# A change to a kernel

A Trainium2 kernel in raw Bass. Each change is traced through the code before it is run; then its result is given, and at the end why.

## The inputs

From the reference program:

~~~python
D_MODEL = 1024
BATCH = 1
SEQ = 512
DEPTH = 1
DEC_BATCH = 8
DEC_SEQ = 4
PAST_LEN = 2048
PAGE_SIZE = 128
N_HEADS = 8
HEAD_DIM = 64
D_ATTN = N_HEADS * HEAD_DIM
MOBA_BLOCK = 256
MOBA_TOPK = 3
Q_BLOCK = 128
N_GROUPS = 8
D_SGU = 512
GROUP_DIM = D_SGU // N_GROUPS
CHUNK = 128
N_BUCKETS = 32
MAX_DISTANCE = 128
EPS = 1e-6
LN_EPS = 1e-5
SPLIT_POINTS = (D_ATTN, 2 * D_ATTN, 3 * D_ATTN, 4 * D_ATTN, 4 * D_ATTN + D_SGU, 4 * D_ATTN + 2 * D_SGU, 4 * D_ATTN + 3 * D_SGU, 4 * D_ATTN + 3 * D_SGU + D_MODEL)
D_IN_PROJ = 4 * D_ATTN + 3 * D_SGU + 2 * D_MODEL
kernel_name = 'hybrid_moba_gmlp_decode_step'
_drawn_inputs = setup_inputs
def setup_inputs(seed: int = 0) -> dict:
    key = jax.random.key(seed)
    ks = jax.random.split(key, 18)
    n_pages = PAST_LEN // PAGE_SIZE
    n_used = DEC_BATCH * n_pages
    n_phys = (5 * n_used) // 4
    nrm = jax.random.normal
    f32 = jnp.float32
    x_prompt = nrm(ks[0], (BATCH, SEQ, D_MODEL), f32)
    x_sample = nrm(ks[1], (DEC_BATCH, DEC_SEQ, D_MODEL), f32)
    cache_k = nrm(ks[2], (DEPTH, n_phys, PAGE_SIZE, N_HEADS, HEAD_DIM), f32)
    cache_v = nrm(ks[3], (DEPTH, n_phys, PAGE_SIZE, N_HEADS, HEAD_DIM), f32)
    page_table = jax.random.permutation(ks[4], n_phys)[:n_used].reshape(DEC_BATCH, n_pages).astype(jnp.int32)
    rel_bias = 0.5 * nrm(ks[5], (N_BUCKETS, N_HEADS), f32)
    norm_g = 1.0 + 0.1 * nrm(ks[6], (DEPTH, D_MODEL), f32)
    w_in = nrm(ks[7], (DEPTH, D_MODEL, D_IN_PROJ), f32) * D_MODEL ** -0.5
    sgu_ln_g = 1.0 + 0.1 * nrm(ks[8], (DEPTH, D_SGU), f32)
    sgu_ln_b = 0.02 * nrm(ks[9], (DEPTH, D_SGU), f32)
    w_s = nrm(ks[10], (DEPTH, N_GROUPS, CHUNK, CHUNK), f32) * CHUNK ** -0.5
    b_s = 1.0 + 0.1 * nrm(ks[11], (DEPTH, N_GROUPS, CHUNK), f32)
    w_pa = nrm(ks[12], (DEPTH, D_ATTN, D_MODEL), f32) * D_ATTN ** -0.5
    w_pb = nrm(ks[13], (DEPTH, D_SGU, D_MODEL), f32) * D_SGU ** -0.5
    w_o = nrm(ks[14], (DEPTH, D_MODEL, D_MODEL), f32) * D_MODEL ** -0.5
    final_norm_g = 1.0 + 0.1 * nrm(ks[15], (D_MODEL,), f32)
    return {'x_prompt': x_prompt, 'x_sample': x_sample, 'cache_k': cache_k, 'cache_v': cache_v,
            'page_table': page_table, 'rel_bias': rel_bias, 'norm_g': norm_g, 'w_in': w_in,
            'sgu_ln_g': sgu_ln_g, 'sgu_ln_b': sgu_ln_b, 'w_s': w_s, 'b_s': b_s,
            'w_pa': w_pa, 'w_pb': w_pb, 'w_o': w_o, 'final_norm_g': final_norm_g}
def setup_inputs(seed=0):
    import zlib
    import numpy as np
    out = dict(_drawn_inputs(seed))
    spreads = {}
    factors = {'cache_k': 3.185, 'cache_v': 2.94, 'sgu_ln_b': 2.893, 'b_s': 2.74}
    for name, (base, spread) in spreads.items():
        noise = np.random.default_rng([zlib.crc32(name.encode()), seed]).standard_normal(out[name].shape)
        drawn = base * np.exp(spread * noise) if base else spread * noise
        out[name] = jnp.asarray(drawn.astype(out[name].dtype))
    for name, factor in factors.items():
        out[name] = (out[name] * factor).astype(out[name].dtype)
    return out
~~~

## The kernel

This version passes the check below. Parts that the changes do not touch are left out, as marked.

~~~python
import math
from contextlib import ExitStack
import numpy as np
import concourse.bass as bass
from concourse import mybir
F32 = mybir.dt.float32
F32R = mybir.dt.float32r
I32 = mybir.dt.int32
ALU = mybir.AluOpType
ACT = mybir.ActivationFunctionType
AX = mybir.AxisListType
P = 128
DM = 1024
SEQ = 512
NB = 8
TD = 4
NSR = NB * TD
ROWS = SEQ + NSR
HALF = ROWS // 2
KC = DM // P
NH = 8
HD = 64
DA = NH * HD
PAIRS = DA // P
# ... lines 25 to 29 left out
NBUCK = 32
# ... lines 31 to 37 left out
VLEN = 384
KR = 5
VR_ = 4
KB = 6
N_QKV = 12
T_GA, T_GMA, T_GV, T_GU, T_GB, T_GMB, T_PB, T_PA, T_WO = 12, 16, 24, 28, 32, 36, 44, 48, 52
# ... lines 44 to 46 left out
GA, GB, GMA, GU, GV, GMB = 0, 4, 8, 16, 20, 16
PIECES = [(2 * i, 2 * i + 1) for i in range(6)] + [(12,), (13,), (14,), (15,)]
# ... lines 49 to 67 left out
I_E15, I_ELOC, I_EVEC, I_VMASK, I_LOCM = 0, 512, 640, 1024, 1408
I_COLS = 1664
# ... lines 70 to 95 left out
def matmuls_before(n):
    if n <= T_PB:
        return 2 * n
    return 2 * T_PB + 4 * min(n - T_PB, 8) + 2 * max(n - T_WO, 0)
# ... lines 100 to 110 left out
def build(nc, x_p, x_s, cache_k, cache_v, page_table, rel_bias, norm_g, w_in, ln_g, ln_b, w_s, b_s, w_pa, w_pb,
          w_o, fin_g, cst, ini, sgc, y_p, y_s, k_p, v_p, k_s, v_s, sgu_s):
    with ExitStack() as ctx:
# ... lines 114 to 124 left out
        XH = sb("XH", [P, KC, ROWS], F32R)
        XL = sb("XL", [P, KC, ROWS], F32R)
        WRAW = sb("WRAW", [P, 2, KC, 2 * P])
        WH = sb("WH", [P, 2, KC, P], F32R)
        WL = sb("WL", [P, 2, KC, P], F32R)
# ... lines 130 to 133 left out
        VRAW = sb("VRAW", [P, VR_, DA])
        qk_at = top[0]
        QT = sb("QT", [P, PAIRS, ROWS])
        KTS = sb("KTS", [P, PAIRS, ROWS])
# ... lines 138 to 142 left out
        G = sb("G", [P, 24, ROWS])
# ... lines 144 to 147 left out
        LOCS = sb("LOCS", [32, NB, 32])
        B15 = at("B15", [P, P], F32, top[0] - 4 * NB * 32)[96:128, :]
        VS = sb("VS", [P, DA])
# ... lines 151 to 172 left out
        LMX0 = sb("LMX0", [P, NB])
        LMX = sb("LMX", [P, NB])
# ... lines 175 to 177 left out
        NHALF = sb("NHALF", [P, 1])
# ... lines 179 to 182 left out
        XR = at("XR", [P, 5, DM], F32, o); o += 5 * DM * 4
        GBC = at("GBC", [P, DM], F32, o); o += DM * 4
        JUNK = at("JUNK", [P, DM], F32, o); o += DM * 4
        INI = at("INI", [NBUCK, I_COLS], F32, o); o += I_COLS * 4
        TAB = at("TAB", [NBUCK, NH], F32, o); o += NH * 4
        TB = at("TB", [NBUCK, TD, P], F32, o); o += TD * P * 4
        VEC = at("VEC", [NH, VLEN], F32, o); o += VLEN * 4
        GROW = at("GROW", [1, DM], F32, o); o += DM * 4
        ONE = at("ONE", [1, P], F32, o); o += P * 4
        assert o <= g_at + 24 * ROWS * 4
        RS = at("RS", [P, 4, 4, P], F32, g_at + GB * ROWS * 4)
        VT = at("VT", [P, 2, ROWS], F32, g_at + GMA * ROWS * 4)
# ... lines 195 to 199 left out
        VEX = at("VEX", [P, 8, DA], F32, o)
        VN = at("VN", [P, 4, DA], F32, o); o += 4 * DA * 4
        VNS = at("VNS", [NSR, DA], F32, o); o += DA * 4
        WSR = at("WSR", [P, NH, P], F32, o); o += NH * P * 4
        TZ = at("TZ", [P, 2, PAIRS, P], F32, o - NH * P * 4)
        WST = at("WST", [P, NH, P], F32, o); o += NH * P * 4
        WSB = at("WSB", [NSR, NH, NSR], F32, o); o += NH * NSR * 4
# ... lines 207 to 210 left out
        BST = at("BST", [P, 2, 8], F32, o); o += 64
        assert o <= g_at, (o, g_at)
        MH = at("MH", [P, KC, ROWS], F32R, mh_at)
        ML = at("ML", [P, KC, ROWS], F32R, kv_at)
        assert kv_at + 4 * KC * ROWS <= v_at
        FX = [at(f"FX{r}", [P, DM], F32, (x_at + 8704 + 4096 * r) if r < 2 else (x_at + 17408 + 8704 + 4096 * (r - 2)) if r < 4 else v_at)
              for r in range(5)]
        FG = at("FG", [P, DM], F32, v_at + 4096)
        FJ = at("FJ", [P, DM], F32, g_at + GB * ROWS * 4)
        FT = 16
# ... lines 221 to 226 stand in the diff
        vec_d = nc.dram_tensor("vec_scratch", [NH, VLEN], F32, kind="Internal").ap()
        x_ld = [sem(f"x_ld{r}") for r in range(5)]
        id_ld, cst_ld, ini_ld, pt_ld, g_ld, w0_ld = (sem(n) for n in ("id_ld", "cst_ld", "ini_ld", "pt_ld", "g_ld", "w0_ld"))
        gbc_pe, gbc_ok = sem("gbc_pe"), sem("gbc_ok")
        w_ld = [sem("w_ld0"), sem("w_ld1")]
        k_ld = [sem(f"k_ld{i}") for i in range(KR)]
        v_ld = [sem(f"v_ld{i}") for i in range(VR_ + 8)]
        zero_ok, ss_ok, ms_ok, rstd_ok, xn_ok = sem("zero_ok"), sem("ss_ok"), sem("ms_ok"), sem("rstd_ok"), sem("xn_ok")
        xt_pe, xt_hi, xt_lo = sem("xt_pe"), sem("xt_hi"), sem("xt_lo")
        tb_ok, tab_pe, tab_ok, vec_st, tph_ld = sem("tb_ok"), sem("tab_pe"), sem("tab_ok"), sem("vec_st"), sem("tph_ld")
        w_hi, w_lo, pj = sem("w_hi"), sem("w_lo"), sem("pj")
        pj_ev = [sem("pj_ev0"), sem("pj_ev1")]
# ... lines 239 to 257 left out
        def wait(eng, s, v):
            if v > 0:
                eng.wait_ge(s, v)
# ... lines 261 to 270 left out
        def _(sp):
            def load_w(m):
                wait(sp, w_lo, 2 * m - 2)
                slot = m % 2
                if 2 * m >= T_WO:
                    c = (m - T_WO // 2) * 2 * P
                    sp.dma_start(WRAW[:, slot], w_o[0, :, c:c + 2 * P].rearrange("(k p) n -> p k n", p=P)).then_inc(w_ld[slot], 16)
                elif 2 * m >= T_PB:
                    src = w_pb if 2 * m < T_PA else w_pa
                    for x in range(2):
                        c = m % 2 * 4 * P + x * 2 * P
                        sp.dma_start(WRAW[:, slot, 4 * x:4 * x + 4, :],
                                     src[0, :, c:c + 2 * P].rearrange("(k p) n -> p k n", p=P)).then_inc(w_ld[slot], 16)
                else:
                    c = COLUMN[2 * m] * P
# ... lines 286 to 293 stand in the diff
            c = COLUMN[0] * P
            sp.dma_start(WRAW[:, 0, :, 0:P], w_in[0, :, c:c + P].rearrange("(k p) n -> p k n", p=P)).then_inc(w0_ld, 16)
            load_x(3)
            sp.dma_start(XR[0:NSR, 4, :], x_s.rearrange("b t d -> (b t) d")).then_inc(x_ld[4], 16)
            sp.dma_start(WRAW[:, 0, :, P:2 * P], w_in[0, :, c + P:c + 2 * P].rearrange("(k p) n -> p k n", p=P)).then_inc(w_ld[0], 16)
            load_w(1)
            sp.dma_start(INI[:], ini).then_inc(ini_ld, 16)
            sp.dma_start(TAB[:], rel_bias).then_inc(ini_ld, 16)
            sp.dma_start(CST[:, P:], cst[:, P:]).then_inc(cst_ld, 16)
            sp.dma_start(PTB[:], page_table.rearrange("(a b) n -> a (b n)", a=1)).then_inc(pt_ld, 16)
            k_regs = [sp.alloc_register(f"k_page{j}") for j in range(4)]
            v_regs = [sp.alloc_register(f"v_page{j}") for j in range(4)]
            def load_k(i):
                if i % 4 == 0:
                    sp.load(k_regs, PTB[0:1, i:i + 4])
                wait(sp, kt_pe, i - KR + 1)
                page = sp.snap(k_regs[i % 4], min_val=0, max_val=cache_k.shape[1] - 1)
                sp.dma_start(KRAW[:, i % KR, :], cache_k[0, bass.ds(page, 1)].rearrange("a p h d -> (a p) (h d)")).then_inc(k_ld[i % KR], 16)
            def load_v(i):
                place, _, prior = value_place(i)
                if i % 4 == 0:
                    sp.load(v_regs, PTB[0:1, i:i + 4])
                if prior is not None:
                    sp.wait_ge(pv_pe, prior + 1)
                page = sp.snap(v_regs[i % 4], min_val=0, max_val=cache_v.shape[1] - 1)
                dst = VRAW[:, place, :] if place < VR_ else VEX[:, place - VR_, :]
                sp.dma_start(dst, cache_v[0, bass.ds(page, 1)].rearrange("a p h d -> (a p) (h d)")).then_inc(v_ld[place], 16)
# ... lines 321 to 329 left out
            for t in range(STEPS):
# ... lines 331 to 346 left out
                if t == 134:
                    sp.wait_ge(pj, matmuls_before(T_PB))
                    for r in range(4):
                        sp.dma_start(FX[r][:], x_p[0, r * P:(r + 1) * P, :]).then_inc(fx_ld, 16)
                if t == 84:
# ... lines 352 to 354 left out
                    sp.dma_start(LNG[:], bass.AP(ln_g.tensor, ln_g.offset, [[0, P], [1, DA]])).then_inc(ln_ld, 16)
                    sp.dma_start(LNB[:], bass.AP(ln_b.tensor, ln_b.offset, [[0, P], [1, DA]])).then_inc(ln_ld, 16)
                if t == 92:
                    sp.wait_ge(wsb_ok, 1)
                    for e in range(2):
                        sp.dma_start(BSB[e * HD:(e + 1) * HD], bass.AP(b_s.tensor, b_s.offset + e * P, [[0, HD], [2 * P, PAIRS], [1, P]])).then_inc(bs_ld, 16)
            for m in range(26, N_TILES // 2):
                load_w(m)
                if m == 26:
                    sp.wait_ge(pv_pe, PAGES)
                    sp.dma_start(FX[4][0:NSR, :], x_s.rearrange("b t d -> (b t) d")).then_inc(fx_ld, 16)
                    sp.dma_start(FG[:], bass.AP(fin_g.tensor, fin_g.offset, [[0, P], [1, DM]])).then_inc(fg_ld, 16)
# ... lines 367 to 376 left out
        def _(pe):
            mm = pe.matmul
            def half(n, h, XA=XH, XB=XL):
                if h == 0:
                    pe.wait_ge(w_lo, n + 1)
                wait(pe, pj_ev[h], evictions_before(n))
                cols = slice(h * HALF, (h + 1) * HALF)
                for i in range(KC):
# ... lines 385 to 389 left out
                    for w, x in ((WH, XA), (WH, XB), (WL, XA)):
                        last = mm(BK[h][:, 0:HALF], w[:, n % 2, k, :], x[:, k, cols], start=(i == 0 and w is WH and x is XA),
                                  stop=(i == KC - 1 and w is WL))
                    if i == KC - 1:
                        last.then_inc(pj, 1)
                    yield
            def branch(n, x, h, u, XA, XB):
                if u % 4 == 0:
                    pe.wait_ge(w_lo, n + 1)
                if u < 2:
                    pe.wait_ge(pj_ev[u], T_PB)
# ... lines 401 to 404 left out
                bank = MB[u % 4]
                cols = slice(h * HALF, (h + 1) * HALF)
                for k in range(4):
                    for w, y in ((WH, XA), (WH, XB), (WL, XA)):
                        last = mm(bank[:, 0:HALF], w[:, n % 2, 4 * x + k, :], y[:, k, cols], start=(k == 0 and w is WH and y is XA),
                                  stop=(k == 3 and w is WL))
                    if k == 3:
                        last.then_inc(pj, 1)
                    yield
            def run(g, steps=99):
# ... lines 415 to 436 stand in the diff
                pe.wait_ge(pj_ev[0], n + 1)
                pe.wait_ge(pj_ev[1], n + 1)
                wait(pe, rs_ev, i - 1)
                bp, bs = BK[4 + 2 * (i % 2)], BK[5 + 2 * (i % 2)]
                src = KTS[:, n - 4] if n < 8 else VT[:, n % 2]
# ... lines 442 to 460 stand in the diff
                    for t in range(TD):
                        mm(BK[3][0:32, 0:32], TB[:, t, 0:32], INI[:, I_ELOC + t * 32:I_ELOC + (t + 1) * 32], start=(t == 0), stop=(t == 3))
                    mm(BK[3][0:NH, 64:64 + VLEN], TAB[:], INI[:, I_EVEC:I_EVEC + VLEN], start=True, stop=True).then_inc(tab_pe, 1)
                if n - 1 >= 4:
                    rows(n - 1)
                if n == 9:
                    pe.wait_ge(qc_ok, 4)
                    pe.wait_ge(tab_ok, 1)
                    for b in range(NB):
                        for c in range(PAIRS):
                            last = mm(BK[3][0:32, b * 32:(b + 1) * 32], QC[:, b, c, :], KTS[:, c, SEQ:ROWS], start=(c == 0), stop=(c == PAIRS - 1))
                    last.then_inc(loc_pe, 1)
                if n == N_QKV - 1:
                    pe.wait_ge(loc_ok, 1)
                    pe.wait_ge(cst_ld, 16)
                    mm(BK[2][:, 0:NB], SUM, LMX0[:], start=True, stop=True).then_inc(lmx_pe, 1)
                run(half(n, 1))
            pe.wait_ge(lmx_ok, 1)
            def turn_page(i):
                pe.wait_ge(k_ld[i % KR], 16 * (i // KR + 1))
                if i % 2 == 0:
                    wait(pe, kt_act, i // 2)
# ... lines 483 to 488 left out
                else:
                    wait(pe, kt_dve, i // 2)
                    if i >= 21 and i % 16 == 5:
                        pe.wait_ge(lm_ev, i // 16)
                for c in range(PAIRS):
                    last = pe.transpose(BK[2 + i % 2][:, c * P:(c + 1) * P], KRAW[:, i % KR, c * P:(c + 1) * P], IDN)
                last.then_inc(kt_pe, 1)
            def page_scores(q):
# ... lines 497 to 499 left out
                if x == 0:
                    wait(pe, ex_ok, b)
                for c in range(PAIRS):
                    for j in range(4):
                        last = mm(SCB[32 * j:32 * j + 32, x * P:(x + 1) * P], QC[:, b, c, :], KT[:, (4 * q + j) % KB, c, :],
                                  start=(c == 0), stop=(c == PAIRS - 1))
                last.then_inc(sc_pe, 1)
            def page_values(v):
                b, p = v // NPG, v % NPG
                place, loads, _ = value_place(v)
                vals = VRAW[:, place] if place < VR_ else VEX[:, place - VR_]
                pe.wait_ge(v_ld[place], 16 * loads)
                if p == 0:
                    pe.wait_ge(pt_ev, b + 1)
                    wait(pe, ots_ok, b)
                j, x = p % 4, p // 4
                for c in range(PAIRS):
                    last = mm(OUT[32 * c:32 * c + 32, 0:P], PT[:, x, 32 * j:32 * j + 32], vals[:, c * P:(c + 1) * P],
# ... lines 518 to 530 left out
            def gate_sums(b, t):
                bk = other_bank(t)
                pe.wait_ge(r_ok, b + 1)
                mm(bk[:, 0:24], SUM, R[:], start=True, stop=True).then_inc(gm_pe, 1)
# ... lines 535 to 540 left out
            def turn_local(b, t):
                bk = other_bank(t)
                pe.transpose(bk[0:32, 64:96], SCL[:], IDN[0:32, 0:32])
                mm(bk[:, 0:5], SUM, L2[:], start=True, stop=True, skip_group_check=True).then_inc(lm_pe, 1)
            def turn_out(b, t):
                bk = other_bank(t)
                pe.wait_ge(ots_ok, b + 1)
                pe.wait_ge(pt_ev, min(b + 2, NB))
                pe.transpose(bk[:, 0:P], OTS[:], IDN).then_inc(ot_pe, 1)
            def prompt_scores(i):
# ... lines 551 to 553 left out
                wait(pe, av_ev, i)
# ... lines 555 to 598 left out
            def spatial(r):
                pe.wait_ge(vn_ok, r + 1)
                pe.wait_ge(vr_ev, min(r + 4, 5))
                wait(pe, z_ev, r - 1)
# ... lines 603 to 628 left out
            for t in range(STEPS):
# ... lines 630 to 648 left out
                if t == 139:
                    turn_out(NB - 1, t)
# ... lines 651 to 664 left out
                run(fill, 2)
            run(fill, 999)
            def out_rows(u):
                kk, r = u // 5, u % 5
                n = P if r < 4 else NSR
                wait(pe, h_ok, u - 3)
                for j in range(4):
                    last = pe.transpose(BK[4 + u % 4][0:n, j * P:(j + 1) * P], G[:, FT + 4 * kk + j, r * P:r * P + n], IDN)
# ... lines 673 to 675 left out
            for n in range(T_WO, N_TILES):
                run(half(n, 0, MH, ML))
                second = half(n, 1, MH, ML)
                if n == T_WO + 4:
                    pe.wait_ge(pj_ev[0], evictions_before(n))
                    pe.wait_ge(pj_ev[1], evictions_before(n))
                    for u in range(5):
                        out_rows(u)
                if n == N_TILES - 1:
                    run(second, 4)
                    pe.wait_ge(pj_ev[0], evictions_before(N_TILES))
                    out_rows(5)
                    out_rows(6)
                run(second)
            pe.wait_ge(pj_ev[1], evictions_before(N_TILES))
            for u in range(7, 10):
                out_rows(u)
        @block.scalar
        def _(act):
            def copy(o, i):
                return act.activation(o, i, ACT.Copy)
            def split_hi(n):
                m = n // 2
                if n == 0:
# ... lines 700 to 706 stand in the diff
                act.wait_ge(x_ld[r], 16)
                wait(act, ss_ok, r)
                act.activation(JUNK[0:n], XR[0:n, r, :], ACT.Square, accum_out=SS[0:n, r:r + 1]).then_inc(ss_ok, 1)
            def x_hi(r):
                n = P if r < 4 else NSR
# ... lines 712 to 731 stand in the diff
                        act.wait_ge(xt_lo, 10)
                    if n >= 10:
                        act.wait_ge(rows_pe, n - 5)
                    cols = slice(h * HALF, (h + 1) * HALF)
                    dst = QT[:, n, cols] if n < 4 else KTS[:, n - 4, cols] if n < 8 else VT[:, n % 2, cols]
                    copy(dst, BK[h][:, 0:HALF]).then_inc(pj_ev[h], 1)
                split_hi(n + 2)
            def page_out(i):
                act.wait_ge(kt_pe, i + 1)
                wait(act, sc_pe, (i - KB) // 4 + 1)
                copy(KT[:, i % KB], BK[2][:].rearrange("p (c n) -> p c n", c=PAIRS)).then_inc(kt_act, 1)
            def evict(n, h):
                act.wait_ge(pj, 2 * n + h + 1)
                cols = slice(h * HALF, (h + 1) * HALF)
                src = BK[h][:, 0:HALF]
                if T_GA <= n < T_GMA or T_GB <= n < T_GMB:
                    if T_GB <= n < T_GB + 2 and h == 0:
                        act.wait_ge(ge_dve, 14 + 2 * (n - T_GB))
                    act.activation(TG[:, n % 2, cols], src, ACT.Tanh, scale=0.5).then_inc(tg_ok, 1)
                elif n < T_GV:
# ... lines 752 to 754 left out
                    act.activation(G[:, GMA + n - T_GMA, cols], src, ACT.Tanh, scale=0.5).then_inc(pj_ev[h], 1)
                elif n < T_GU:
                    copy(G[:, GV + n - T_GV, cols], src).then_inc(pj_ev[h], 1)
                elif n < T_GB:
                    copy(G[:, GU + n - T_GU, cols], src).then_inc(pj_ev[h], 1)
                else:
# ... lines 761 to 765 left out
                    act.activation(G[:, GMB + j, cols], src, ACT.Tanh, scale=0.5).then_inc(pj_ev[h], 1)
            def gelu_square(g):
                n = T_GV + g
                src = G[:, (GV if g < 4 else GU) + g % 4]
                act.wait_ge(pj_ev[0], n + 1)
                act.wait_ge(pj_ev[1], n + 1)
                wait(act, ge_dve, 2 * g - 2)
                act.activation(TG[:, g % 2], src, ACT.Square, scale=GELU_S).then_inc(ge_act, 1)
# ... lines 774 to 776 left out
            def exponentials(b):
                act.wait_ge(eb_ok, b + 1)
                wait(act, lm_pe, b)
                wait(act, pt_pe, b)
# ... lines 781 to 783 left out
                act.activation(SCL[:], LOCS[:, b, :], ACT.Exp, bias=NEGM[0:32, :], scale=1.0 / UNIT, accum_out=L2[0:32, 4:5]).then_inc(ex_ok, 1)
            def probs_out(b):
                act.wait_ge(pt_pe, b + 1)
                copy(PT[:], BK[2][:].rearrange("p (x n) -> p x n", x=4)).then_inc(pt_ev, 1)
            def prompt_exp(i):
                n = (i % 4 + 1) * P
                act.wait_ge(pm_ok, i + 1)
                wait(act, at_pe, i)
# ... lines 792 to 794 left out
            def prompt_out(i):
                n = (i % 4 + 1) * P
                act.wait_ge(at_pe, i + 1)
                wait(act, av_pe, i)
                copy(APT[:, 0, 0:n], BK[6][:, 0:n]).then_inc(a0_ok, 1)
            def mix_high(m):
                n, x, h = unit_of(PIECES[m][0])
                j = mix_column(mix_tile(n), x)
                cols = slice(h * HALF, (h + len(PIECES[m])) * HALF)
# ... lines 804 to 806 left out
                copy(MH[:, j, cols], G[:, GMA + j, cols]).then_inc(mx_hi, 1)
            for t in range(STEPS):
# ... lines 809 to 816 left out
                if t % 4 == 0 and t > 128:
                    split_hi(T_PB + 2 + (t - 132) // 4)
# ... lines 819 to 830 left out
                if t == 111:
                    act.wait_ge(yb_ok, 5)
                    copy(YBH[:], G[:, GB:GB + 4, :]).then_inc(ybh_ok, 1)
                if t == 130:
                    act.wait_ge(av_ev, 16)
                    act.wait_ge(pj, matmuls_before(T_PB))
                    copy(XH[:, 0:4, 0:SEQ], G[:, GA:GA + 4, 0:SEQ]).then_inc(yah_ok, 1)
                if t == 141:
                    act.wait_ge(ya_ok, 1)
                    copy(XH[:, 0:4, SEQ:ROWS], G[:, GA:GA + 4, SEQ:ROWS]).then_inc(yah_ok, 1)
            for n in range(T_PA, T_WO):
                split_hi(n + 1)
# ... lines 843 to 847 left out
            def squares_of(r, kk, done):
                n = P if r < 4 else NSR
                act.wait_ge(h_ok, 5 * kk + r + 1)
                wait(act, done, r)
                half = slice(512 * kk, 512 * kk + 512)
                act.activation(FJ[0:n, half], FX[r][0:n, half], ACT.Square, accum_out=SS[0:n, 8 * kk + r:8 * kk + r + 1]).then_inc(done, 1)
            for n in range(T_WO, N_TILES):
                if n + 1 < N_TILES:
                    split_hi(n + 1)
                for h in range(2):
                    if n == N_TILES - 1 and h == 1:
                        squares_of(0, 1, fss_ok)
                    act.wait_ge(pj, matmuls_before(n) + h + 1)
                    copy(G[:, FT + n - T_WO, h * HALF:(h + 1) * HALF], BK[h][:, 0:HALF]).then_inc(pj_ev[h], 1)
# ... lines 862 to 864 left out
                squares_of(r, 1, fss_ok)
        @block.vector
        def _(dve):
            chain = [0]
            def link(ins):
                ins.then_inc(dchain, 1)
                chain[0] += 1
                dve.wait_ge(dchain, chain[0])
            def f32(t):
                return t.bitcast(F32)
# ... lines 875 to 893 stand in the diff
                dve.tensor_scalar(MS[0:n, r:r + 1], SS[0:n, r:r + 1], 1.0 / DM, EPS, ALU.mult, ALU.add).then_inc(ms_ok, 1)
# ... lines 895 to 901 stand in the diff
            def x_lo(r):
                n = P if r < 4 else NSR
                for kk in range(2):
# ... lines 905 to 911 stand in the diff
                normalise(r)
# ... lines 913 to 918 stand in the diff
            x_lo(3)
            x_lo(4)
            dve.wait_ge(ini_ld, 32)
            tab = TAB[:]
            for t in range(TD):
# ... lines 924 to 935 stand in the diff
                dve.wait_ge(rows_pe, i + 1)
                if n < 8:
                    dve.tensor_copy(RS[:, n % 4], bp[:].rearrange("p (r n) -> p r n", r=4))
                    dve.tensor_copy(RSS[:, n % 4], bs[0:NSR, 0:P]).then_inc(rs_ev, 1)
                else:
                    vc = slice((n - 8) * P, (n - 7) * P)
                    dve.tensor_copy(VROW[:, :, vc], bp[:].rearrange("p (r n) -> p r n", r=4))
                    dve.tensor_copy(VS[0:NSR, vc], bs[0:NSR, 0:P]).then_inc(rs_ev, 1)
            for n in range(N_QKV):
                if n < 4:
                    dve.wait_ge(pj_ev[1], n + 1)
                    for e in range(2):
                        rr = slice(e * HD, (e + 1) * HD)
                        last = dve.tensor_copy(QC[rr, :, n, 8 * n + 4 * e:8 * n + 4 * e + 4], QT[rr, n, SEQ:ROWS].rearrange("p (b t) -> p b t", t=TD))
                    last.then_inc(qc_ok, 1)
                if n - 1 >= 4:
                    rows_out(n - 1)
                if n == 10:
                    dve.wait_ge(loc_pe, 1)
                    dve.wait_ge(tab_ok, 1)
                    link(dve.tensor_tensor(LOCS[:], BK[3][0:32, 0:256].rearrange("p (b n) -> p b n", b=NB), LOCS[:], ALU.add))
                    dve.tensor_reduce(LMX0[0:32, :], LOCS[:], AX.X, ALU.max).then_inc(loc_ok, 1)
                if n == N_QKV - 1:
# ... lines 959 to 964 stand in the diff
                dve.tensor_copy(KT[:, i % KB], BK[3][:].rearrange("p (c n) -> p c n", c=PAIRS)).then_inc(kt_dve, 1)
            def silu(n, h):
                k = n - T_GA if n < T_GMA else 4 + n - T_GB
                if n == T_GB and h == 0:
                    dve.wait_ge(rs_st, 16 * 16)
                dve.wait_ge(tg_ok, 2 * k + h + 1)
                cols = slice(h * HALF, (h + 1) * HALF)
                g = (GA + n - T_GA) if n < T_GMA else (GB + n - T_GB)
                dve.scalar_tensor_tensor(out=G[:, g, cols], in0=TG[:, n % 2, cols], scalar=1.0, in1=BK[h][:, 0:HALF], op0=ALU.add,
                                         op1=ALU.mult).then_inc(pj_ev[h], 1)
            def gelu_inner(g):
                src = G[:, (GV if g < 4 else GU) + g % 4]
                dve.wait_ge(ge_act, 2 * g + 1)
                dve.scalar_tensor_tensor(out=TG[:, g % 2], in0=TG[:, g % 2], scalar=1.0, in1=src, op0=ALU.add, op1=ALU.mult).then_inc(ge_dve, 1)
            def gelu_outer(g):
                src = G[:, (GV if g < 4 else GU) + g % 4]
                dve.wait_ge(ge_act, 2 * g + 2)
                dve.scalar_tensor_tensor(out=src, in0=TG[:, g % 2], scalar=1.0, in1=src, op0=ALU.add, op1=ALU.mult).then_inc(ge_dve, 1)
            def gate_product(c):
                dve.wait_ge(pj_ev[0], T_GB + c + 1)
                dve.wait_ge(pj_ev[1], T_GB + c + 1)
                dve.wait_ge(ge_dve, 2 * (4 + c) + 2)
                dve.tensor_tensor(G[:, GB + c], G[:, GB + c], G[:, GU + c], ALU.mult).then_inc(ug_ok, 1)
            def block_sums(b):
                dve.wait_ge(sc_pe, 4 * b + 4)
                sc = SCB[:].rearrange("p (x n) -> p x n", x=4)
                link(dve.tensor_reduce(KP[:, 0, :], sc, AX.X, ALU.add))
                last_page = SCB[96:128, 3 * P:4 * P]
                link(dve.tensor_tensor(last_page, last_page, B15, ALU.add))
                link(dve.tensor_reduce(KP[:, 1, :], sc, AX.X, ALU.max))
                own, pair, kp = CST[:, C_OWN:C_OWN + 4], CST[:, C_PAIR:C_PAIR + 2], KP[:]
                dve.tensor_tensor(R[:, 0:8].rearrange("p (x j) -> p x j", x=4), bass.AP(pair.tensor, pair.offset, [list(pair.ap[0]), [0, 4], [1, 2]]),
                                  bass.AP(kp.tensor, kp.offset, [list(kp.ap[0]), [1, 4], [0, 2]]), ALU.mult)
                dve.tensor_tensor(R[:, 8:24].rearrange("p (x j) -> p x j", x=4), bass.AP(own.tensor, own.offset, [list(own.ap[0]), [0, 4], [1, 4]]),
                                  bass.AP(kp.tensor, kp.offset + 4, [list(kp.ap[0]), [1, 4], [0, 4]]), ALU.mult).then_inc(r_ok, 1)
            def choose(b):
# ... lines 1001 to 1004 left out
                by_m = bass.AP(ga.tensor, ga.offset, [list(ga.ap[0]), [0, 8], [1, 8]])
                by_n = bass.AP(ga.tensor, ga.offset, [list(ga.ap[0]), [1, 8], [0, 8]])
# ... lines 1007 to 1009 left out
                link(dve.tensor_tensor(CM1[:], CM1[:], CM2[:], ALU.add))
                link(dve.tensor_reduce(RANK[:], CM1[:], AX.X, ALU.add))
                link(dve.tensor_scalar(SEL[:], RANK[:], TOPK - 0.5, NEG, ALU.is_ge, ALU.mult))
                dve.tensor_tensor(OWN[:], sel.rearrange("p (x j) -> p x j", x=4), bass.AP(pair.tensor, pair.offset, [list(pair.ap[0]), [0, 4], [1, 2]]), ALU.mult)
                link(dve.tensor_tensor(BMX[:].rearrange("p (n j) -> p n j", n=8), GS[:, 8:24].rearrange("p (n j) -> p n j", n=8),
                                       bass.AP(sel.tensor, sel.offset, [list(sel.ap[0]), [1, 8], [0, 2]]), ALU.add))
                dve.tensor_reduce(OWS[:], OWN[:], AX.X, ALU.add)
                link(dve.tensor_reduce(M1[:], BMX[:], AX.X, ALU.max))
                link(dve.tensor_scalar(NEGM[:], M1[:], LMX[:, b:b + 1], -1.0 / UNIT, ALU.max, ALU.mult))
                dve.tensor_scalar(EB[:], OWS[:], NEGM[:], None, ALU.add).then_inc(eb_ok, 1)
            def local_out(b):
                dve.wait_ge(lm_pe, b + 1)
                dve.tensor_copy(PLT[0:32, :], BK[3][0:32, 64:96])
                dve.tensor_reduce(LT[:], BK[3][:, 0:5], AX.X, ALU.add).then_inc(lm_ev, 1)
# ... lines 1024 to 1028 left out
            def sample_out(b):
                dve.wait_ge(ot_pe, b + 1)
                src = BK[2][:, 0:P]
# ... lines 1032 to 1036 left out
            def prompt_max(i):
# ... lines 1038 to 1042 left out
                for e in range(2):
                    bk = BK[6 + e]
                    bias = TPH[:, 2 * c + e, 0:w]
                    add = dve.tensor_tensor(bk[:, n - w:n], bk[:, n - w:n], bass.AP(bias.tensor, bias.offset + w - 1, [list(bias.ap[0]), [-1, w]]), ALU.add)
# ... lines 1047 to 1057 left out
            def prompt_out(i):
                n = (i % 4 + 1) * P
                dve.wait_ge(at_pe, i + 1)
                wait(dve, av_pe, i)
                dve.tensor_copy(APT[:, 1, 0:n], BK[7][:, 0:n]).then_inc(a1_ok, 1)
            def prompt_gate(i):
                c, y = i // 4, i % 4
                dve.wait_ge(av_pe, i + 1)
                if y == 0:
                    dve.wait_ge(pj_ev[0], T_GA + c + 1)
                    dve.wait_ge(pj_ev[1], T_GA + c + 1)
# ... lines 1069 to 1077 left out
            def mask_sample_mixing():
                dve.wait_ge(wsb_pe, 1)
                dg = SGC[0:32, T_DIAG:T_DIAG + 32]
                dve.tensor_tensor(WSB[:], BK[6][0:32, 0:256].rearrange("p (g n) -> p g n", g=NH),
                                  bass.AP(dg.tensor, dg.offset, [list(dg.ap[0]), [0, NH], [1, 32]]), ALU.mult).then_inc(wsb_ok, 1)
            def norm_rows(r):
                n = P if r < 4 else NSR
                bk = BK[6 + r % 2]
                dst = VN[:, r, :] if r < 4 else VNS[:]
# ... lines 1087 to 1091 left out
                dve.tensor_scalar(MS[0:n, r:r + 1], BST[0:n, 1, 1:2], 4.0 * LN_EPS, None, ALU.add).then_inc(var_ok, 1)
                dve.scalar_tensor_tensor(out=dst, in0=bk[0:n, :], scalar=BST[0:n, 1, 0:1], in1=LNG[0:n], op0=ALU.subtract, op1=ALU.mult).then_inc(vr_ev, 1)
            def norm_scale(r):
                n = P if r < 4 else NSR
                dst = VN[:, r, :] if r < 4 else VNS[:]
                dve.wait_ge(vrs_ok, r + 1)
                dve.wait_ge(vr_ev, r + 1)
                dve.scalar_tensor_tensor(out=dst, in0=dst, scalar=RSTD[0:n, r:r + 1], in1=LNB[0:n], op0=ALU.mult, op1=ALU.add).then_inc(vn_ok, 1)
            def spatial(r):
# ... lines 1101 to 1105 left out
                if r < 4:
                    tz, gb = TZ[:, r % 2], G[:, GB:GB + 4, r * P:(r + 1) * P]
                    dve.tensor_tensor(tz, bk[:].rearrange("p (c n) -> p c n", c=PAIRS), BSB[:], ALU.add).then_inc(z_ev, 1)
                else:
                    tz, gb = TZ[:, 0, :, 0:32], G[:, GB:GB + 4, SEQ:ROWS]
                    bsv = BSB[:, :, 0:TD]
                    dve.tensor_tensor(tz.rearrange("p c (b t) -> p c b t", t=TD), bk[:, 0:128].rearrange("p (c b t) -> p c b t", c=PAIRS, t=TD),
                                      bass.AP(bsv.tensor, bsv.offset, [list(bsv.ap[0]), [P, PAIRS], [0, NB], [1, TD]]), ALU.add).then_inc(z_ev, 1)
                dve.wait_ge(z_ev, r + 1)
                dve.scalar_tensor_tensor(out=gb, in0=tz, scalar=0.5, in1=gb, op0=ALU.mult, op1=ALU.mult).then_inc(yb_ok, 1)
            def mixed_b(e):
                n, x, h = T_PB + e // 4, e % 4 // 2, e % 2
                dve.wait_ge(pj, matmuls_before(T_PB) + e + 1)
                g = G[:, GMB + mix_column(mix_tile(n), x), h * HALF:(h + 1) * HALF]
                dve.scalar_tensor_tensor(out=g, in0=g, scalar=1.0, in1=MB[e % 4][:, 0:HALF], op0=ALU.add, op1=ALU.mult).then_inc(mb_ev[e % 4], 1)
            def mixed_a(m):
                for e in PIECES[m]:
                    n, x, h = unit_of(e)
                    j = mix_column(mix_tile(n), x)
                    dve.wait_ge(pj, matmuls_before(T_PA) + e + 1)
# ... lines 1126 to 1129 left out
                    dve.scalar_tensor_tensor(out=g, in0=g, scalar=1.0, in1=MB[e % 4][:, 0:HALF], op0=ALU.add, op1=ALU.mult).then_inc(mb_ev[e % 4], 1)
# ... lines 1131 to 1133 left out
                cols = slice(h * HALF, (h + len(PIECES[m])) * HALF)
                g = G[:, GMA + j, cols]
                dve.tensor_tensor(g, g, G[:, GMB + j, cols], ALU.add).then_inc(mix_ok, 1)
            def mix_low(m):
                n, x, h = unit_of(PIECES[m][0])
                j = mix_column(mix_tile(n), x)
                cols = slice(h * HALF, (h + len(PIECES[m])) * HALF)
                dve.wait_ge(mx_hi, m + 1)
                dve.tensor_tensor(ML[:, j, cols], G[:, GMA + j, cols], f32(MH[:, j, cols]), ALU.subtract).then_inc(mx_lo, 1)
            for t in range(STEPS):
# ... lines 1144 to 1156 left out
                if t == 140:
                    sample_out(NB - 1)
                    dve.wait_ge(ot_ev, NB)
                    dve.tensor_tensor(G[:, GA:GA + 4, SEQ:ROWS], G[:, GA:GA + 4, SEQ:ROWS], ATS[:], ALU.mult).then_inc(ya_ok, 1)
                if t == 142:
                    dve.wait_ge(yah_ok, 2)
                    dve.tensor_tensor(XL[:, 0:4, SEQ:ROWS], G[:, GA:GA + 4, SEQ:ROWS], f32(XH[:, 0:4, SEQ:ROWS]), ALU.subtract).then_inc(yal_ok, 1)
# ... lines 1164 to 1199 left out
                if t == 111:
                    dve.wait_ge(ybh_ok, 1)
                    dve.tensor_tensor(YBL[:], G[:, GB:GB + 4, :], f32(YBH[:]), ALU.subtract).then_inc(ybl_ok, 1)
                if t == 130:
                    dve.wait_ge(yah_ok, 1)
                    dve.tensor_tensor(XL[:, 0:4, 0:SEQ], G[:, GA:GA + 4, 0:SEQ], f32(XH[:, 0:4, 0:SEQ]), ALU.subtract).then_inc(yal_ok, 1)
# ... lines 1206 to 1208 left out
            for m in range(10):
                mixed_a(m)
                if m < 6 and m % 2 == 0 or m == 6:
                    split_lo(T_PA + m // 2 + 1)
# ... lines 1213 to 1215 left out
            def residual(u):
                kk, r = u // 5, u % 5
# ... lines 1218 to 1221 left out
                hx = FX[r][0:n, 512 * kk:512 * kk + 512]
                dve.scalar_tensor_tensor(out=hx, in0=BK[4 + u % 4][0:n, :], scalar=0.25, in1=hx, op0=ALU.mult, op1=ALU.add).then_inc(h_ok, 1)
            for n in range(T_WO, N_TILES):
                if n + 1 < N_TILES:
                    split_lo(n + 1)
# ... lines 1227 to 1229 left out
            for r in range(5):
                n = P if r < 4 else NSR
                dve.wait_ge(fsa_ok, r + 1)
                dve.tensor_scalar(MS[0:n, 8 + r:9 + r], SS[0:n, r:r + 1], 1.0 / DM, EPS, ALU.mult, ALU.add).then_inc(fma_ok, 1)
            def final_square(r):
# ... lines 1235 to 1237 left out
                dve.scalar_tensor_tensor(out=MS[0:n, r:r + 1], in0=SS[0:n, 8 + r:9 + r], scalar=1.0 / DM, in1=MS[0:n, 8 + r:9 + r], op0=ALU.mult,
                                         op1=ALU.add).then_inc(fms_ok, 1)
# ... lines 1240 to 1256 left out
                final_scale(r)
        @block.gpsimd
        def _(pool):
            def f32(t):
                return t.bitcast(F32)
            def inverse_root(r, ready, done):
                n = P if r < 4 else NSR
                pool.wait_ge(ready, r + 1)
                wait(pool, done, r)
                pool.tensor_tensor(RSTD[0:n, r:r + 1], MS[0:n, r:r + 1], NHALF[0:n], ALU.pow).then_inc(done, 1)
# ... lines 1267 to 1278 stand in the diff
            pool.dma_start(TPH[:], bass.AP(vec_d.tensor, vec_d.offset + 1, [[1, P], [VLEN, NH], [1, 2 * P]])).then_inc(tph_ld, 16)
            for n in range(4, N_QKV):
                pool.wait_ge(rs_ev, n - 4 + 1)
                to_p, to_s = ((k_p, k_s), (v_p, v_s))[n // 4 - 1]
                cols = slice(n % 4 * P, (n % 4 + 1) * P)
                by_rows, by_sample = (RS[:, n % 4], RSS[:, n % 4]) if n < 8 else (VROW[:, :, cols], VS[0:NSR, cols])
                pool.dma_start(to_p[0, 0].rearrange("(r p) h d -> p r (h d)", p=P)[:, :, cols], by_rows).then_inc(rs_st, 16)
                pool.dma_start(to_s[0].rearrange("b t h d -> (b t) (h d)")[:, cols], by_sample).then_inc(rs_st, 16)
            for r in range(5):
                inverse_root(r, var_ok, vrs_ok)
# ... lines 1289 to 1292 left out
_INS = ["x_prompt", "x_sample", "cache_k", "cache_v", "page_table", "rel_bias", "norm_g", "w_in", "sgu_ln_g", "sgu_ln_b",
        "w_s", "b_s", "w_pa", "w_pb", "w_o", "final_norm_g"]
_OUTS = [(1, SEQ, DM), (NB, TD, DM), (1, 1, SEQ, NH, HD), (1, 1, SEQ, NH, HD), (1, NB, TD, NH, HD), (1, NB, TD, NH, HD), (1, NB, TD, DA)]
def kernel(**inputs):
# ... lines 1297 to 1301 left out
    named += list(zip(("constants", "setup_constants", "gating_constants"), constants()))
# ... lines 1303 to 1310 left out
~~~

## The check

Each version is built for the chip and then run in the instruction-level simulator with its race detector on. The run must end, and the outputs must be finite and agree with the reference within bounds. A version can fail by a data race, a semaphore race, a deadlock, NaN or inf, wrong values, a read of memory that it has not written, or a refusal by the build. The simulator fills memory that was never written with NaN and refuses most reads of bytes that still belong to an earlier tile.

## Change 1, to the kernel above

~~~diff
--- before.py
+++ after.py
@@ -221,6 +221,8 @@
         BK = [ctx.enter_context(nc.psum_tensor(f"BK{i}", [P, 512], F32)) for i in range(8)]
         SCB, OUT = BK[4], BK[5]
         MB = [BK[0], BK[1], BK[6], BK[7]]
+        TX = [BK[i] for i in (4, 5, 6, 7, 3, 1, 4, 5, 6, 7)]
+        EARLY = [[BK[0], BK[1]], [BK[2], BK[3]]]
         IDN = CST[:, C_ID:C_ID + P]
         SUM = CST[:, C_SUM:C_SUM + P]
         TRI = CST[:, C_TRI:C_TRI + 64].rearrange("p (n m) -> p n m", n=8)
@@ -286,8 +288,8 @@
                     sp.dma_start(WRAW[:, slot], w_in[0, :, c:c + 2 * P].rearrange("(k p) n -> p k n", p=P)).then_inc(w_ld[slot], 16)
             def load_x(r):
                 sp.dma_start(XR[:, r, :], x_p[0, r * P:(r + 1) * P, :]).then_inc(x_ld[r], 16)
+            sp.dma_start(GROW[:], norm_g).then_inc(g_ld, 16)
             load_x(0)
-            sp.dma_start(GROW[:], norm_g).then_inc(g_ld, 16)
             sp.dma_start(CST[:, 0:P], cst[:, 0:P]).then_inc(id_ld, 16)
             load_x(1)
             load_x(2)
@@ -415,22 +417,26 @@
                 for _ in range(steps):
                     if next(g, 0) == 0:
                         break
+            def warm(count):
+                for _ in range(count):
+                    mm(BK[0][:, 0:256], VS[:, 0:P], VS[:, 0:256], start=True, stop=True)
+            pe.wait_ge(zero_ok, 2)
+            warm(3)
             pe.wait_ge(g_ld, 16)
-            pe.wait_ge(zero_ok, 8)
             for x in range(2):
-                last = mm(BK[6 + x][:], ONE[:], GROW[:, 512 * x:512 * x + 512], start=True, stop=True)
+                last = mm(BK[2 + x][:], ONE[:], GROW[:, 512 * x:512 * x + 512], start=True, stop=True)
             last.then_inc(gbc_pe, 1)
+            warm(4)
             pe.wait_ge(id_ld, 16)
             def turn_x(u):
                 r, kk = u // 2, u % 2
                 n = P if r < 4 else NSR
                 wait(pe, xn_ok, r + 1)
-                wait(pe, xt_lo, u - 3)
-                if u == 2:
-                    pe.wait_ge(gbc_ok, 1)
+                if u >= 6:
+                    pe.wait_ge(xt_lo, u - 5)
                 for j in range(4):
                     k = 4 * kk + j
-                    last = pe.transpose(BK[4 + u % 4][:, j * n:(j + 1) * n], XR[0:n, r, k * P:(k + 1) * P], IDN[0:n, 0:n])
+                    last = pe.transpose(TX[u][:, j * n:(j + 1) * n], XR[0:n, r, k * P:(k + 1) * P], IDN[0:n, 0:n])
                 last.then_inc(xt_pe, 1)
             def rows(n):
                 i = n - 4
@@ -442,19 +448,40 @@
                 for r in range(4):
                     pe.transpose(bp[:, r * P:(r + 1) * P], src[:, r * P:(r + 1) * P], IDN)
                 pe.transpose(bs[0:NSR, 0:P], src[:, SEQ:ROWS], IDN).then_inc(rows_pe, 1)
+            def early(n, h):
+                pe.wait_ge(w_hi, n + 1)
+                cols = slice(h * HALF, (h + 1) * HALF)
+                for w, x in ((WH, XH), (WL, XH), (WH, XL)):
+                    if w is WL:
+                        pe.wait_ge(w_lo, n + 1)
+                    if x is XL and n == 0:
+                        pe.wait_ge(xt_lo, 10 if h else 6)
+                    for k in range(KC):
+                        if w is WH and x is XH and n == 0 and k % 4 == 0:
+                            pe.wait_ge(xt_hi, (9 if h else 5) + k // 4)
+                        last = mm(EARLY[n][h][:, 0:HALF], w[:, n % 2, k, :], x[:, k, cols], start=(k == 0 and w is WH and x is XH),
+                                  stop=(k == KC - 1 and x is XL))
+                        if k == KC - 1 and x is XL:
+                            last.then_inc(pj, 1)
+                        yield
             for u in range(6):
                 turn_x(u)
-            pe.wait_ge(xt_lo, 6)
-            for n in range(N_QKV):
+                if u in (1, 3):
+                    warm(2)
+            run(early(0, 0))
+            first = early(1, 0)
+            run(first, 16)
+            turn_x(6)
+            turn_x(7)
+            run(first)
+            turn_x(8)
+            turn_x(9)
+            run(early(0, 1))
+            run(early(1, 1))
+            for n in range(2, N_QKV):
                 first = half(n, 0)
-                if n == 0:
-                    for u in range(6, 10):
-                        run(first, 2 if u > 7 else 1)
-                        turn_x(u)
                 run(first)
-                if n == 0:
-                    pe.wait_ge(xt_lo, 10)
-                if n == 1:
+                if n == 3:
                     pe.wait_ge(tb_ok, 1)
                     for t in range(TD):
                         mm(BK[2][:, 0:P], TB[:, t, :], INI[:, I_E15 + t * P:I_E15 + (t + 1) * P], start=(t == 0), stop=(t == 3))
@@ -700,7 +727,7 @@
                     act.wait_ge(w0_ld, 16)
                 else:
                     act.wait_ge(w_ld[m % 2], w_need(m))
-                wait(act, pj, matmuls_before(n - 1) if n > 1 else 0)
+                wait(act, pj, 3 if n == 2 else matmuls_before(n - 1) if n > 1 else 0)
                 copy(WH[:, n % 2], WRAW[:, m % 2, :, n % 2 * P:(n % 2 + 1) * P]).then_inc(w_hi, 1)
             def squares(r):
                 n = P if r < 4 else NSR
@@ -712,20 +739,28 @@
                 for kk in range(2):
                     u = 2 * r + kk
                     act.wait_ge(xt_pe, u + 1)
-                    copy(XH[:, 4 * kk:4 * kk + 4, r * P:r * P + n], BK[4 + u % 4][:, 0:4 * n].rearrange("p (k n) -> p k n", k=4)).then_inc(xt_hi, 1)
+                    copy(XH[:, 4 * kk:4 * kk + 4, r * P:r * P + n], TX[u][:, 0:4 * n].rearrange("p (k n) -> p k n", k=4)).then_inc(xt_hi, 1)
             squares(0)
+            act.wait_ge(gbc_pe, 1)
+            copy(GBC[:, 512:DM], BK[3][:]).then_inc(gbc_ok, 1)
             squares(1)
             squares(2)
             x_hi(0)
             split_hi(0)
             x_hi(1)
             x_hi(2)
+            split_hi(1)
             squares(3)
             squares(4)
-            split_hi(1)
             x_hi(3)
             x_hi(4)
-            for n in range(N_QKV):
+            for h in range(2):
+                for n in range(2):
+                    act.wait_ge(pj, 2 * h + n + 1)
+                    copy(QT[:, n, h * HALF:(h + 1) * HALF], EARLY[n][h][:, 0:HALF]).then_inc(pj_ev[h], 1)
+                    if h == 1:
+                        split_hi(n + 2)
+            for n in range(2, N_QKV):
                 for h in range(2):
                     act.wait_ge(pj, 2 * n + h + 1)
                     if n == 8 and h == 0:
@@ -875,19 +910,17 @@
             def split_lo(n):
                 dve.wait_ge(w_hi, n + 1)
                 dve.tensor_tensor(WL[:, n % 2], WRAW[:, n // 2 % 2, :, n % 2 * P:(n % 2 + 1) * P], f32(WH[:, n % 2]), ALU.subtract).then_inc(w_lo, 1)
+            dve.memset(ONE[:], 1.0).then_inc(zero_ok, 1)
+            dve.memset(VS[:], 0.0).then_inc(zero_ok, 1)
+            dve.memset(NHALF[:], -0.5).then_inc(zero_ok, 1)
             dve.memset(TB[:], 0.0).then_inc(zero_ok, 1)
-            dve.memset(NHALF[:], -0.5).then_inc(zero_ok, 1)
             dve.memset(QC[:], 0.0).then_inc(zero_ok, 1)
-            dve.memset(VS[:], 0.0).then_inc(zero_ok, 1)
             dve.memset(PLT[:], 0.0).then_inc(zero_ok, 1)
             dve.memset(L2[:], 0.0).then_inc(zero_ok, 1)
             dve.memset(LMX0[:], 0.0).then_inc(zero_ok, 1)
-            dve.memset(ONE[:], 1.0).then_inc(zero_ok, 1)
             dve.wait_ge(zero_ok, 8)
             dve.wait_ge(gbc_pe, 1)
-            for x in range(2):
-                last = dve.tensor_copy(GBC[:, 512 * x:512 * x + 512], BK[6 + x][:])
-            last.then_inc(gbc_ok, 1)
+            dve.tensor_copy(GBC[:, 0:512], BK[2][:]).then_inc(gbc_ok, 1)
             def mean_square(r):
                 n = P if r < 4 else NSR
                 dve.wait_ge(ss_ok, r + 1)
@@ -895,7 +928,7 @@
             def normalise(r):
                 n = P if r < 4 else NSR
                 if r == 0:
-                    dve.wait_ge(gbc_ok, 1)
+                    dve.wait_ge(gbc_ok, 2)
                 dve.wait_ge(rstd_ok, r + 1)
                 dve.scalar_tensor_tensor(out=XR[0:n, r, :], in0=XR[0:n, r, :], scalar=RSTD[0:n, r:r + 1], in1=GBC[0:n], op0=ALU.mult,
                                          op1=ALU.mult).then_inc(xn_ok, 1)
@@ -905,7 +938,7 @@
                     u = 2 * r + kk
                     dve.wait_ge(xt_hi, u + 1)
                     dst = slice(r * P, r * P + n)
-                    dve.tensor_tensor(XL[:, 4 * kk:4 * kk + 4, dst], BK[4 + u % 4][:, 0:4 * n].rearrange("p (k n) -> p k n", k=4),
+                    dve.tensor_tensor(XL[:, 4 * kk:4 * kk + 4, dst], TX[u][:, 0:4 * n].rearrange("p (k n) -> p k n", k=4),
                                       f32(XH[:, 4 * kk:4 * kk + 4, dst]), ALU.subtract).then_inc(xt_lo, 1)
             for r in range(3):
                 mean_square(r)
@@ -913,6 +946,8 @@
             x_lo(0)
             x_lo(1)
             x_lo(2)
+            dve.wait_ge(w_lo, 1)
+            split_lo(1)
             for r in range(3, 5):
                 mean_square(r)
                 normalise(r)
@@ -924,12 +959,6 @@
                 last = dve.tensor_copy(TB[:, t, t:t + 125:4].rearrange("p (g h) -> p g h", g=4),
                                        bass.AP(tab.tensor, tab.offset, [list(tab.ap[0]), [0, 4], [1, NH]]))
             last.then_inc(tb_ok, 1)
-            dve.wait_ge(tab_pe, 1)
-            dve.tensor_copy(B15, BK[2][96:128, 0:P])
-            src = BK[3][0:32, 0:32]
-            dve.tensor_tensor(LOCS[:], bass.AP(src.tensor, src.offset, [list(src.ap[0]), [0, NB], [1, 32]]),
-                              INI[:, I_LOCM:I_LOCM + 256].rearrange("p (b n) -> p b n", b=NB), ALU.add)
-            dve.tensor_tensor(VEC[:], BK[3][0:NH, 64:64 + VLEN], INI[0:NH, I_VMASK:I_VMASK + VLEN], ALU.add).then_inc(tab_ok, 1)
             def rows_out(n):
                 i = n - 4
                 bp, bs = BK[4 + 2 * (i % 2)], BK[5 + 2 * (i % 2)]
@@ -959,6 +988,13 @@
                     dve.wait_ge(lmx_pe, 1)
                     dve.tensor_copy(LMX[:], BK[2][:, 0:NB]).then_inc(lmx_ok, 1)
                 split_lo(n + 2)
+                if n == 1:
+                    dve.wait_ge(tab_pe, 1)
+                    dve.tensor_copy(B15, BK[2][96:128, 0:P])
+                    src = BK[3][0:32, 0:32]
+                    dve.tensor_tensor(LOCS[:], bass.AP(src.tensor, src.offset, [list(src.ap[0]), [0, NB], [1, 32]]),
+                                      INI[:, I_LOCM:I_LOCM + 256].rearrange("p (b n) -> p b n", b=NB), ALU.add)
+                    dve.tensor_tensor(VEC[:], BK[3][0:NH, 64:64 + VLEN], INI[0:NH, I_VMASK:I_VMASK + VLEN], ALU.add).then_inc(tab_ok, 1)
             def page_out(i):
                 dve.wait_ge(kt_pe, i + 1)
                 wait(dve, sc_pe, (i - KB) // 4 + 1)
@@ -1267,12 +1303,9 @@
             pool.wait_ge(zero_ok, 8)
             for r in range(5):
                 inverse_root(r, ms_ok, rstd_ok)
-                if r == 2 or r == 4:
-                    n = r // 2 - 1
-                    pool.wait_ge(w_hi, n + 1)
-                    if n:
-                        pool.wait_ge(w_lo, n)
-                    pool.tensor_tensor(WL[:, n], WRAW[:, 0, :, n * P:(n + 1) * P], f32(WH[:, n]), ALU.subtract).then_inc(w_lo, 1)
+                if r == 2:
+                    pool.wait_ge(w_hi, 1)
+                    pool.tensor_tensor(WL[:, 0], WRAW[:, 0, :, 0:P], f32(WH[:, 0]), ALU.subtract).then_inc(w_lo, 1)
             pool.wait_ge(tab_ok, 1)
             pool.dma_start(vec_d, VEC[:]).then_inc(vec_st, 16)
             pool.wait_ge(vec_st, 16)
~~~

### Trace

1. The diff in order.
 - New names: `TX` = banks 4,5,6,7,3,1,4,5,6,7 for u = 0..9, and `EARLY` = [[BK0,BK1],[BK2,BK3]].
 - SP: the `GROW` load is issued before `load_x(0)`.
 - PE: `warm` matmuls on `VS` into BK0. The wait on `zero_ok` falls from 8 to 2. The norm broadcast moves from BK6/7 to BK2/3. `turn_x` uses `TX` with new waits. `early(n, h)` replaces `half` for n = 0, 1. The table matmuls move from n = 1 to n = 3.
 - ACT: `split_hi(2)` waits for `pj` 3. `x_hi` reads `TX`. ACT copies half of `GBC`, `split_hi(1)` moves up, and an h-outer eviction loop serves tiles 0 and 1.
 - DVE: memsets reordered, half of `GBC`, `split_lo(1)` added, and the table evacuation moved after `split_lo(3)`.
 - Pool: only the low part of tile 0 remains.

2. Memsets and warm-up. DVE issues `ONE`, then `VS`, each incrementing `zero_ok`. Does value 2 name exactly these two? The Trainium skill on ScalarE/VectorE/GpSimdE queues calls them strict FIFO, and each increment fires on its instruction's completion, so 2 covers `ONE` and `VS`. `warm` reads `VS[:, 0:P]` and `VS[:, 0:256]`, all zeros, and writes 256 fp32 columns of BK0. Shapes are [128,128] by [128,256], both F32, which is legal. Nobody reads the result, and `early(0, 0)` begins BK0 with `start=True` on the same engine. `VS[0:NSR]` is rewritten only in `rows_out(8)` and later, behind `rows_pe`, which PE posts after all warm-ups.

3. PE lost its wait for 8. Its later operands are `TB` (behind `tb_ok`), `QC` (`qc_ok`) and `LMX0` (`loc_ok`). All three signals come from DVE after its own `dve.wait_ge(zero_ok, 8)`. Pool also keeps its wait of 8 before `NHALF`.

4. Broadcast. PE writes BK2 and BK3 after `g_ld` 16, and the last matmul posts `gbc_pe`. DVE copies BK2 and ACT copies BK3: different banks, disjoint columns of `GBC`. Two engines increment `gbc_ok`, so could one increment satisfy a consumer? The printed consumer is `dve.wait_ge(gbc_ok, 2)`, the full total; the old PE wait for 1 is gone. That removed wait guarded reuse of the broadcast banks. The first reuse is now `turn_x(4)` into BK3, which needs `xn_ok` 3, and every normalise follows `gbc_ok` 2. BK2 is next used by `early(1, 0)`, later still.

5. Transposes. u = 0..3 use fresh banks 4..7, u = 4 uses BK3, and u = 5 uses BK1, still unused. u = 6 reuses BK4 and waits `xt_lo` 1; u = 7 waits 2, u = 8 waits 3, u = 9 waits 4. Those are the counts for u = 0..3. `x_lo` itself follows `xt_hi`, so both readers of the bank are done and they never read it together.

6. `early(0, 0)`. Columns 0:272 need row blocks 0, 1 and 2. For k = 0 it waits `xt_hi` 5 (u = 4, the kk = 0 half); for k = 4 it waits 6 (u = 5). Before `XL` it waits `xt_lo` 6. For h = 1, columns 272:544 end in block 4: `xt_hi` 9 and 10, then `xt_lo` 10. `early(1, h)` has no such waits but always follows `early(0, h)` on PE. `WL` is guarded by `w_lo` n + 1. Start is at k = 0 of WH by XH, stop at k = 7 of WH by XL, one group per bank.

7. Does `early(0, 1)` overwrite BK1 while u = 5 is being read? `early(0, 0)` already waited for `xt_lo` 6, which is that read. `early(1, 1)` uses BK3, last read at `xt_lo` 5. `run(first, 16)` stops after both XH passes; the transposes for u = 6, 7 go to BK4 and BK5, so the open group in BK2 keeps its bits.

8. `w_lo` has two writers. Pool posts the first after `w_hi` 1. DVE executes `dve.wait_ge(w_lo, 1)` before `split_lo(1)`, so value 1 can only mean tile 0 and value 2 tile 1. `load_w(2)` needs 2, after all readers of WRAW slot 0. The second half of that slot is covered by `w_hi` 2, behind ACT's `w_ld[0]` wait.

9. Eviction order. PE posts `pj` as (0,0)=1, (1,0)=2, (0,1)=3, (1,1)=4. ACT waits `2 * h + n + 1`, giving 1, 2, 3, 4: matching. `split_hi(2)` overwrites `WH[:, 0]` after `pj` 3, and the last reader is `early(0, 1)`, number 3. `split_hi(3)` waits 4, correct for slot 1. DVE's writes of WL wait `w_hi` 3 and 4, so they inherit this. `QC` needs QT columns 512:544, in half 1, with `pj_ev[1]` 1 and 2 in n order.

10. Start-up progress. ACT's `x_hi(0)` needs `turn_x(0)`, then normalise(0), then `gbc_ok` 2; ACT has already copied its half. `split_hi(1)` follows `x_hi(2)`, needing `xt_pe` 6, and PE reaches that with no `xt_lo` wait. Pool passes `w_hi` 1, and DVE gets `w_lo` 1 and `w_hi` 2. `turn_x(6)` needs `xn_ok` 4: normalise(3) follows `split_lo(1)`, mean_square(3) and Pool's root, none of which depend on PE past `turn_x(5)`. No cycle there.

11. Moved table work. At n = 3, `half(3, 0)` runs first and needs `w_lo` 4, which DVE posts in `split_lo(3)` just before waiting `tab_pe`. It also needs three `pj_ev[0]` increments; ACT evicts tile 2 without needing `tab_ok`. BK2 is free by that count, and BK3 is free because `half(2, 1)` waited for two `pj_ev[1]` increments. The body of `evictions_before` is left out; its use with one eviction per tile fits the printed `pj_ev` waits of n + 1. PE then posts `tab_pe`, so this closes without a cycle.

12. Do `INI` or `VEC` get overwritten before the later read? RS starts 8704 bytes into G and ends at 16896; VT spans 17408 to 21760. The base of `XR` is left out; if it is `g_at`, INI starts at 28672, beyond both. Later G evictions follow PE's n = 9 `tab_ok` wait through `pj`, which covers DVE's reads of `INI`. B15 and LOCS are next consumed behind `tab_ok`. `rows(4)` uses BK4/BK5, free since PE waited `xt_lo` 10 inside `early(0, 1)`, which replaces the removed explicit wait.

13. Forecast. No printed line leaves a fault. The riskiest access is the early use of transpose banks BK1 and BK3 as accumulators; `pe.wait_ge(xt_lo, 10 if h else 6)` closes it. The remaining risk lies in omitted lines such as the address base and `evictions_before`. The version is expected to pass.

Verdict before the run: it passes the check (chance of passing: 90 in 100).

### Result

The version passed the check. It also gave the right result on a Trainium2 chip.

## Why change 1 passed

A near version deadlocked:

~~~text
DeadlockException: Deadlock detected!
simulate(): machine quiescent with 19 timeline(s) still parked — deadlock:
  core 0 I-10570: parked on SemWait { wait: SyncWait { sync_type: semaphore, id: 142, ant_name: Some("tab_ok"), wait_mode: sem_ge_imm, wait_value: Some(1), wait_reg: None }, receive_overhead_ns: 8 }
  core 0 I-156: parked on SemWait { wait: SyncWait { sync_type: semaphore, id: 146, ant_name: Some("w_lo"), wait_mode: sem_ge_imm, wait_value: Some(4), wait_reg: None }, receive_overhead_ns: 0 }
[cut]
~~~

From that version to this one:

~~~diff
--- before.py
+++ after.py
@@ -960,10 +960,4 @@
                                        bass.AP(tab.tensor, tab.offset, [list(tab.ap[0]), [0, 4], [1, NH]]))
             last.then_inc(tb_ok, 1)
-            dve.wait_ge(tab_pe, 1)
-            dve.tensor_copy(B15, BK[2][96:128, 0:P])
-            src = BK[3][0:32, 0:32]
-            dve.tensor_tensor(LOCS[:], bass.AP(src.tensor, src.offset, [list(src.ap[0]), [0, NB], [1, 32]]),
-                              INI[:, I_LOCM:I_LOCM + 256].rearrange("p (b n) -> p b n", b=NB), ALU.add)
-            dve.tensor_tensor(VEC[:], BK[3][0:NH, 64:64 + VLEN], INI[0:NH, I_VMASK:I_VMASK + VLEN], ALU.add).then_inc(tab_ok, 1)
             def rows_out(n):
                 i = n - 4
@@ -995,4 +989,11 @@
                     dve.tensor_copy(LMX[:], BK[2][:, 0:NB]).then_inc(lmx_ok, 1)
                 split_lo(n + 2)
+                if n == 1:
+                    dve.wait_ge(tab_pe, 1)
+                    dve.tensor_copy(B15, BK[2][96:128, 0:P])
+                    src = BK[3][0:32, 0:32]
+                    dve.tensor_tensor(LOCS[:], bass.AP(src.tensor, src.offset, [list(src.ap[0]), [0, NB], [1, 32]]),
+                                      INI[:, I_LOCM:I_LOCM + 256].rearrange("p (b n) -> p b n", b=NB), ALU.add)
+                    dve.tensor_tensor(VEC[:], BK[3][0:NH, 64:64 + VLEN], INI[0:NH, I_VMASK:I_VMASK + VLEN], ALU.add).then_inc(tab_ok, 1)
             def page_out(i):
                 dve.wait_ge(kt_pe, i + 1)
~~~

The easiest place to break was the table exchange between PE and DVE. PE issues the table matmuls at `if n == 3:`, after `run(first)` for `half(3, 0)`. That half opens with `pe.wait_ge(w_lo, n + 1)`, value 4, and `half(2, 0)` needs 3. DVE supplies 3 and 4 in its tile loop, by `split_lo(n + 2)` at n = 0 and n = 1. The printed version therefore places `dve.wait_ge(tab_pe, 1)` after `split_lo(3)`, under `if n == 1:`.

The near version waited for `tab_pe` before that loop. By then `w_lo` had only two increments, one from Pool's `WL[:, 0]` and one from `split_lo(1)`. PE could not pass `half(2, 0)`, so `tab_pe` never came. Neither did `tab_ok`.

The message fits. The wait on `w_lo` for 4 is likely SP in `load_w(3)`, since 2 * 3 - 2 = 4; PE's own wait for 3 would lie in the cut part. The wait on `tab_ok` is likely Pool's `pool.wait_ge(tab_ok, 1)`.

In the kernel before the change the same DVE wait stood ahead of the loop safely: PE did the table work at `if n == 1:`, needing `w_lo` 2, which Pool alone supplied. The deciding rule comes from the code: before an engine waits on its partner's signal, it must issue the increments that the partner needs from it to reach that signal.

The trace in hindsight. The forecast was right. Step 11 decided it: it puts `split_lo(3)` "just before waiting `tab_pe`", which is exactly what the near version lacked. Step 13 named the reuse of BK1 and BK3 as riskiest; the near run shows that the table order was at least as fragile. Step 3 is false in "Its later operands are `TB`", `QC` and `LMX0`: `L2`, also cleared by a DVE memset, is a PE operand in `mm(bk[:, 0:5], SUM, L2[:]`. Step 11 rested on the left-out `evictions_before`, and step 12 on a guessed base for `XR`. The pass settles that neither doubt breaks this run, without giving their values. The separate chip result supports correctness there too.

To carry over. When a producer's work moves to a later loop trip, list the semaphore values that trip needs and check that the consumer issues its share of them before it waits for the product.
